# Producing the high and low halves of the transposed, modulated activations in `to_hT` from PSUM with both engines

A Trainium2 kernel in Tile, reviewed for correctness before it was run.

## The reference

~~~python
import math
import jax
import jax.numpy as jnp
from jax import lax
import numpy as np
D_MODEL = 1024
BATCH = 1
SEQ = 256
DEPTH = 2
CTX_LEN = 256
GRID_W = 64
N_EVEN = (DEPTH + 1) // 2
N_ODD = DEPTH // 2
ALPHA = (2.0 * DEPTH) ** 0.25
BETA = (8.0 * DEPTH) ** -0.25
N_MOD = 9
D_FF = 2816
LN_EPS = 1e-6
D_FOURIER = D_MODEL // 2
FOURIER_GROUPS = 8
D_HYENA = D_MODEL // 2
HY_ORDER = 2
HY_SHORT = 3
HY_EMB = 33
HY_HID = 64
HY_FAST_DECAY = 0.3
HY_SLOW_DECAY = 1.5
HY_TARGET = 1e-2
EV_IN = D_FOURIER + (HY_ORDER + 1) * D_HYENA
CHUNK = 64
GLA_HEADS = 4
GLA_DK = D_MODEL // 16
GLA_DV = D_MODEL // 8
GLA_RANK = 16
GLA_TAU = 16.0
D_GLA = GLA_HEADS * GLA_DV
HG_HEADS = 4
HG_D = 128
D_HG = HG_HEADS * HG_D
OD_SIZES = (GLA_HEADS * GLA_DK, GLA_HEADS * GLA_DK, D_GLA, D_GLA, GLA_RANK, GLA_RANK,
            D_HG, D_HG, D_HG, D_HG, D_HG)
OD_IN = sum(OD_SIZES)
kernel_name = 'hybrid_fourier_hyena_gla_hgrn2_prefix_dit'
def _split(p, sizes):
    idx = np.cumsum(np.array(sizes))[:-1].tolist()
    return jnp.split(p, idx, axis=-1)
def _ln(x):
    xf = x.astype(jnp.float32)
    mu = jnp.mean(xf, axis=-1, keepdims=True)
    var = jnp.mean(jnp.square(xf - mu), axis=-1, keepdims=True)
    return (xf - mu) * lax.rsqrt(var + LN_EPS)
def _modulate(x, shift, scale):
    return (_ln(x) * (1.0 + scale) + shift).astype(x.dtype)
def _post_ln(x, y, g, b):
    z = ALPHA * x.astype(jnp.float32) + y.astype(jnp.float32)
    return (_ln(z) * g + b).astype(x.dtype)
def _rms_heads(o, g):
    of = o.astype(jnp.float32)
    return of * lax.rsqrt(jnp.mean(jnp.square(of), axis=-1, keepdims=True) + LN_EPS) * g
def _ffn_sublayer(x, shift, scale, gate, w_in, w_out, g, b):
    a, u = jnp.split(_modulate(x, shift, scale) @ w_in, 2, axis=-1)
    y = (jax.nn.silu(a) * u) @ w_out
    return _post_ln(x, 0.5 * gate * y, g, b)
def _fourier_mix(a):
    B, L, C = a.shape
    ag = a.astype(jnp.float32).reshape(B, L, FOURIER_GROUPS, C // FOURIER_GROUPS)
    y = jnp.fft.fft2(ag, axes=(1, 3), norm='ortho').real
    return y.reshape(B, L, C).astype(a.dtype)
def _short_conv(u, w, b):
    up = jnp.pad(u, ((0, 0), (1, 1), (0, 0)))
    return up[:, :-2] * w[0] + up[:, 1:-1] * w[1] + up[:, 2:] * w[2] + b
def _hyena_filters(L, w1, b1, w2, b2, w3, freq):
    f32 = jnp.float32
    t = jnp.linspace(0.0, 1.0, L, dtype=f32)[:, None]
    bands = (HY_EMB - 1) // 2
    fr = jnp.linspace(1e-4, bands - 1, bands, dtype=f32)[None, :]
    idx = jnp.arange(L, dtype=f32)[:, None]
    w = 2.0 * math.pi * idx * fr / L
    z = jnp.concatenate([t, jnp.cos(w), -jnp.sin(w)], axis=-1)
    hdn = jnp.sin(freq * (z @ w1 + b1))
    hdn = jnp.sin(freq * (hdn @ w2 + b2))
    h = (hdn @ w3).astype(f32).reshape(L, 2, HY_ORDER, D_HYENA)
    deltas = jnp.abs(jnp.linspace(math.log(HY_TARGET) / HY_SLOW_DECAY,
                                  math.log(HY_TARGET) / HY_FAST_DECAY, D_HYENA, dtype=f32))
    h = h * jnp.exp(-t * deltas)[:, None, None, :]
    fwd, bwd = h[:, 0], h[:, 1]
    k = jnp.concatenate([fwd, jnp.zeros((1, HY_ORDER, D_HYENA), f32), jnp.flip(bwd[1:], axis=0)], axis=0)
    return k / (jnp.sum(jnp.abs(k), axis=0, keepdims=True) + 1e-6)
def _fft_conv(z, k):
    L = z.shape[1]
    Z = jnp.fft.rfft(z, n=2 * L, axis=1)
    K = jnp.fft.rfft(k, n=2 * L, axis=0)
    return jnp.fft.irfft(Z * K[None], n=2 * L, axis=1)[:, :L]
def _hyena(u, conv_w, conv_b, w1, b1, w2, b2, w3, freq, skip):
    L = u.shape[1]
    u = _short_conv(u, conv_w, conv_b)
    v, x1, x2 = jnp.split(u, 3, axis=-1)
    k = _hyena_filters(L, w1, b1, w2, b2, w3, freq)
    z = v.astype(jnp.float32)
    z = x1 * (_fft_conv(z, k[:, 0]) + z * skip[0])
    z = x2 * (_fft_conv(z, k[:, 1]) + z * skip[1])
    return z.astype(u.dtype)
def _even_mixer(h, w_in, w_out, conv_w, conv_b, w1, b1, w2, b2, w3, freq, skip):
    p = h @ w_in
    a, u = p[..., :D_FOURIER], p[..., D_FOURIER:]
    y = jnp.concatenate([_fourier_mix(a), _hyena(u, conv_w, conv_b, w1, b1, w2, b2, w3, freq, skip)], axis=-1)
    return y @ w_out
def _chunked_gla(q, k, v, g, s0):
    dt = v.dtype
    B, L, H, dk = q.shape
    dv = v.shape[-1]
    n = L // CHUNK
    blk = lambda a: a.astype(jnp.float32).reshape(B, n, CHUNK, H, a.shape[-1])
    q, k, v, g = blk(q), blk(k), blk(v), blk(g)
    G = jnp.cumsum(g, axis=2)
    G_last = G[:, :, -1:]
    q_in = q * jnp.exp(G)
    k_in = k * jnp.exp(-G)
    k_out = k * jnp.exp(G_last - G)
    att = jnp.einsum('bnihd,bnjhd->bnhij', q_in, k_in)
    upto_self = jnp.tril(jnp.ones((CHUNK, CHUNK), dtype=bool))
    att = jnp.where(upto_self, att, 0.0)
    o_intra = jnp.einsum('bnhij,bnjhv->bnihv', att, v)
    def step(S, inp):
        qc, kc, vc, dc = inp
        o = jnp.einsum('bihd,bhdv->bihv', qc, S)
        S = dc[..., None] * S + jnp.einsum('bjhd,bjhv->bhdv', kc, vc)
        return S, o
    xs = (jnp.moveaxis(q_in, 1, 0), jnp.moveaxis(k_out, 1, 0), jnp.moveaxis(v, 1, 0),
          jnp.moveaxis(jnp.exp(G_last[:, :, 0]), 1, 0))
    S, o_inter = lax.scan(step, s0.astype(jnp.float32), xs)
    o = o_intra + jnp.moveaxis(o_inter, 0, 1)
    return o.reshape(B, L, H, dv).astype(dt), S
def _final_state(k, v, g):
    G = jnp.cumsum(g.astype(jnp.float32), axis=1)
    w = jnp.exp(G[:, -1:] - G)
    return jnp.einsum('blhd,blhv->bhdv', k.astype(jnp.float32) * w, v.astype(jnp.float32))
def _flip(a):
    return jnp.flip(a, axis=1)
def _scan_two_way(lat, ctx, need_ctx_out):
    q, kf, gf, kb, gb, v = lat
    cq, ckf, cgf, ckb, cgb, cv = ctx
    B, _, H, dk = kf.shape
    dv = v.shape[-1]
    if need_ctx_out:
        s0 = jnp.zeros((B, H, dk, dv), jnp.float32)
        co_f, sf = _chunked_gla(cq, ckf, cv, cgf, s0)
        co_b, sb = _chunked_gla(_flip(cq), _flip(ckb), _flip(cv), _flip(cgb), s0)
        co = co_f + _flip(co_b)
    else:
        sf = _final_state(ckf, cv, cgf)
        sb = _final_state(_flip(ckb), _flip(cv), _flip(cgb))
        co = None
    o_f, _ = _chunked_gla(q, kf, v, gf, sf)
    o_b, _ = _chunked_gla(_flip(q), _flip(kb), _flip(v), _flip(gb), sb)
    return o_f + _flip(o_b), co
def _odd_mixer(h, hc, w_in, w_out, a_up, a_b, gla_g, lb, hg_g, need_ctx_out):
    B, L, _ = h.shape
    rows = L // GRID_W
    def to_col(a):
        return a.reshape((B, rows, GRID_W) + a.shape[2:]).swapaxes(1, 2).reshape(a.shape)
    def from_col(a):
        return a.reshape((B, GRID_W, rows) + a.shape[2:]).swapaxes(1, 2).reshape(a.shape)
    def features(u):
        lead = u.shape[:2]
        heads = lambda a, H: a.reshape(lead + (H, -1))
        qc, kc, vc, rc, af, ab, qd, ffl, fbl, idd, gd = _split(u @ w_in, OD_SIZES)
        q = heads(qc, GLA_HEADS) * (GLA_DK ** -0.5)
        k = heads(kc, GLA_HEADS)
        v = heads(vc, GLA_HEADS)
        gf = heads(jax.nn.log_sigmoid((af @ a_up[0] + a_b[0]).astype(jnp.float32)) / GLA_TAU, GLA_HEADS)
        gb = heads(jax.nn.log_sigmoid((ab @ a_up[1] + a_b[1]).astype(jnp.float32)) / GLA_TAU, GLA_HEADS)
        ff = lb + (1.0 - lb) * jax.nn.sigmoid(ffl.astype(jnp.float32))
        fb = lb + (1.0 - lb) * jax.nn.sigmoid(fbl.astype(jnp.float32))
        gla = (q, k, gf, k, gb, v)
        hg = (heads(qd, HG_HEADS), heads(1.0 - ff, HG_HEADS), heads(jnp.log(ff), HG_HEADS),
              heads(1.0 - fb, HG_HEADS), heads(jnp.log(fb), HG_HEADS), heads(idd, HG_HEADS))
        return gla, hg, heads(rc, GLA_HEADS), heads(gd, HG_HEADS)
    lat_gla, lat_hg, r, g = features(h)
    ctx_gla, ctx_hg, rc, gc = features(hc)
    o_gla, co_gla = _scan_two_way(lat_gla, ctx_gla, need_ctx_out)
    o_hg, co_hg = _scan_two_way(tuple(to_col(a) for a in lat_hg), ctx_hg, need_ctx_out)
    o_hg = from_col(o_hg)
    def readout(og, oh, r_, g_):
        yg = _rms_heads(og, gla_g) * jax.nn.silu(r_.astype(jnp.float32))
        yh = _rms_heads(oh.astype(jnp.float32) * jax.nn.sigmoid(g_.astype(jnp.float32)), hg_g)
        y = jnp.concatenate([yg.reshape(og.shape[:2] + (D_GLA,)), yh.reshape(oh.shape[:2] + (D_HG,))], axis=-1)
        return y.astype(h.dtype) @ w_out
    y = readout(o_gla, o_hg, r, g)
    yc = readout(co_gla, co_hg, rc, gc) if need_ctx_out else None
    return y, yc
def setup_inputs(seed: int = 0) -> dict:
    key = jax.random.key(seed)
    ks = iter(jax.random.split(key, 28))
    D = D_MODEL
    def nrm(shape, scale):
        return jax.random.normal(next(ks), shape, jnp.float32) * scale
    return {
        'x': nrm((BATCH, SEQ, D), 1.0),
        'c': nrm((BATCH, D), 1.0),
        'ctx': nrm((BATCH, CTX_LEN, D), 1.0),
        'c_ctx': nrm((D,), 1.0),
        'mod_w': nrm((DEPTH, D, N_MOD * D), D ** -0.5),
        'mod_b': nrm((DEPTH, N_MOD * D), 0.02),
        'ffn_w_in': nrm((DEPTH, 2, D, 2 * D_FF), D ** -0.5),
        'ffn_w_out': nrm((DEPTH, 2, D_FF, D), D_FF ** -0.5 * BETA),
        'ln_g': 1.0 + nrm((DEPTH, 3, D), 0.02),
        'ln_b': nrm((DEPTH, 3, D), 0.02),
        'ev_w_in': nrm((N_EVEN, D, EV_IN), D ** -0.5),
        'ev_w_out': nrm((N_EVEN, D_FOURIER + D_HYENA, D), (D_FOURIER + D_HYENA) ** -0.5 * BETA),
        'hy_conv_w': nrm((N_EVEN, HY_SHORT, 3 * D_HYENA), HY_SHORT ** -0.5),
        'hy_conv_b': nrm((N_EVEN, 3 * D_HYENA), 0.02),
        'hy_w1': nrm((N_EVEN, HY_EMB, HY_HID), HY_EMB ** -0.5),
        'hy_b1': nrm((N_EVEN, HY_HID), 0.02),
        'hy_w2': nrm((N_EVEN, HY_HID, HY_HID), HY_HID ** -0.5),
        'hy_b2': nrm((N_EVEN, HY_HID), 0.02),
        'hy_w3': nrm((N_EVEN, HY_HID, 2 * HY_ORDER * D_HYENA), HY_HID ** -0.5),
        'hy_freq': 1.0 + nrm((N_EVEN, HY_HID), 0.02),
        'hy_skip': nrm((N_EVEN, HY_ORDER, D_HYENA), 1.0),
        'od_w_in': nrm((N_ODD, D, OD_IN), D ** -0.5),
        'od_w_out': nrm((N_ODD, D_GLA + D_HG, D), (D_GLA + D_HG) ** -0.5 * BETA),
        'gla_a_up': nrm((N_ODD, 2, GLA_RANK, GLA_HEADS * GLA_DK), GLA_RANK ** -0.5),
        'gla_a_b': nrm((N_ODD, 2, GLA_HEADS * GLA_DK), 0.02),
        'gla_norm_g': 1.0 + nrm((N_ODD, GLA_DV), 0.02),
        'hg_lb': nrm((DEPTH, D_HG), 0.1),
        'hg_norm_g': 1.0 + nrm((N_ODD, HG_D), 0.02),
    }
def reference(x, c, ctx, c_ctx, mod_w, mod_b, ffn_w_in, ffn_w_out, ln_g, ln_b,
              ev_w_in, ev_w_out, hy_conv_w, hy_conv_b, hy_w1, hy_b1, hy_w2, hy_b2, hy_w3, hy_freq, hy_skip,
              od_w_in, od_w_out, gla_a_up, gla_a_b, gla_norm_g, hg_lb, hg_norm_g):
    B = x.shape[0]
    sm = jax.nn.softmax(hg_lb.astype(jnp.float32), axis=0)
    lower_bounds = jnp.cumsum(sm, axis=0) - sm[0]
    xc = ctx
    for i in range(DEPTH):
        last = i == DEPTH - 1
        odd = i % 2 == 1
        ctx_used = odd or not last
        j = i // 2
        m = (jax.nn.silu(c) @ mod_w[i] + mod_b[i]).reshape(B, N_MOD, 1, D_MODEL)
        mc = (jax.nn.silu(c_ctx) @ mod_w[i] + mod_b[i]).reshape(N_MOD, D_MODEL)
        x = _ffn_sublayer(x, m[:, 0], m[:, 1], m[:, 2], ffn_w_in[i, 0], ffn_w_out[i, 0], ln_g[i, 0], ln_b[i, 0])
        if ctx_used:
            xc = _ffn_sublayer(xc, mc[0], mc[1], mc[2], ffn_w_in[i, 0], ffn_w_out[i, 0], ln_g[i, 0], ln_b[i, 0])
        h = _modulate(x, m[:, 3], m[:, 4])
        if odd:
            hc = _modulate(xc, mc[3], mc[4])
            y, yc = _odd_mixer(h, hc, od_w_in[j], od_w_out[j], gla_a_up[j], gla_a_b[j], gla_norm_g[j],
                               lower_bounds[i], hg_norm_g[j], not last)
        else:
            ev = (ev_w_in[j], ev_w_out[j], hy_conv_w[j], hy_conv_b[j], hy_w1[j], hy_b1[j],
                  hy_w2[j], hy_b2[j], hy_w3[j], hy_freq[j], hy_skip[j])
            y = _even_mixer(h, *ev)
            yc = _even_mixer(_modulate(xc, mc[3], mc[4]), *ev) if not last else None
        x = _post_ln(x, m[:, 5] * y, ln_g[i, 1], ln_b[i, 1])
        x = _ffn_sublayer(x, m[:, 6], m[:, 7], m[:, 8], ffn_w_in[i, 1], ffn_w_out[i, 1], ln_g[i, 2], ln_b[i, 2])
        if not last:
            xc = _post_ln(xc, mc[5] * yc, ln_g[i, 1], ln_b[i, 1])
            xc = _ffn_sublayer(xc, mc[6], mc[7], mc[8], ffn_w_in[i, 1], ffn_w_out[i, 1], ln_g[i, 2], ln_b[i, 2])
    return x
_drawn_inputs = setup_inputs
def setup_inputs(seed=0):
    import zlib
    import numpy as np
    out = dict(_drawn_inputs(seed))
    spreads = {}
    factors = {'ctx': 2.955,
     'hy_conv_b': 6.292,
     'hy_b1': 8.0,
     'hy_b2': 8.0,
     'hy_freq': 8.0,
     'gla_a_b': 8.0,
     'gla_norm_g': 8.0,
     'hg_lb': 5.137,
     'hg_norm_g': 8.0}
    for name, (base, spread) in spreads.items():
        noise = np.random.default_rng([zlib.crc32(name.encode()), seed]).standard_normal(out[name].shape)
        drawn = base * np.exp(spread * noise) if base else spread * noise
        out[name] = jnp.asarray(drawn.astype(out[name].dtype))
    for name, factor in factors.items():
        out[name] = (out[name] * factor).astype(out[name].dtype)
    return out
~~~

## The kernel before

This version passed the check below.

Parts that the change does not touch are left out, as marked.

~~~python
from contextlib import ExitStack
import numpy as np
import concourse.bass as bass
import concourse.tile as tile
from concourse import mybir
from concourse._compat import with_exitstack
F32 = mybir.dt.float32
F32R = mybir.dt.float32r
BF16 = mybir.dt.bfloat16
I32 = mybir.dt.int32
AF = mybir.ActivationFunctionType
ALU = mybir.AluOpType
PSUM = bass.MemoryType.PSUM
DRAM = bass.MemoryType.DRAM
P = 128
D = 1024
KD = D // P
L = 256
NT = 4
T = 512
FF = 2816
KF = FF // P
ALPHA = 4.0 ** 0.25
EPS = 1e-6
MAGIC = 12582912.0
TWO_PI = 2.0 * np.pi
# ... lines 27 to 29 left out
PI_F = float(np.nextafter(np.float32(np.pi), np.float32(0)))
GATE_ROW = {(0, 2): 0, (0, 5): 1, (0, 8): 2, (1, 2): 3, (1, 5): 4, (1, 8): 5}
COL_OF = {0: 0, 1: 1, 3: 2, 4: 3, 6: 4, 7: 5}
class Stream:
    def __init__(self, nc, pool, tag, bufs, spare, ahead_load, ahead_split):
        self.nc, self.pool, self.tag, self.bufs, self.spare = nc, pool, tag, bufs, spare
        self.units = []
        self.raw, self.split = {}, {}
        self.n_load = self.n_split = self.pos = 0
        self.ahead_load, self.ahead_split = ahead_load, ahead_split
    def add(self, src, split=True, spare=False, pool=False):
        self.units.append((src, split, spare, pool))
    def load_to(self, i):
        while self.n_load <= min(i, len(self.units) - 1):
# ... lines 44 to 47 left out
            else:
                w = self.pool.tile([P, 1024], F32, tag=self.tag, name=f"{self.tag}{j}", bufs=self.bufs)
# ... lines 50 to 52 left out
    def split_to(self, i):
        while self.n_split <= min(i, len(self.units) - 1):
            j = self.n_split
            self.load_to(j + self.ahead_load)
            src, split, spare, pool = self.units[j]
            if split:
                w = self.raw.pop(j)
                if spare:
                    hi, lo = self.spare([P, 1024], F32R, "hi"), self.spare([P, 1024], F32R, "lo")
                else:
                    hi = self.pool.tile([P, 1024], F32R, tag="whi", name=f"whi{j}")
                    lo = self.pool.tile([P, 1024], F32R, tag="wlo", name=f"wlo{j}")
                self.nc.scalar.copy(hi, w)
                self.nc.vector.tensor_tensor(lo, w, hi.bitcast(F32), op=ALU.subtract)
                self.split[j] = (hi, lo)
            self.n_split += 1
    def split_spare(self, i):
        while self.n_split <= i and self.n_split < len(self.units) and self.units[self.n_split][2]:
            self.split_to(self.n_split)
    def get(self, limit=1 << 30):
# ... lines 73 to 75 left out
        self.pos += 1
        return self.split.pop(i) if self.units[i][1] else self.raw.pop(i)
G0 = {"qlh33": 1, "qlh41": 1, "qlh43": 1, "of11": 2, "m0e00": 1, "qot12": 1, "m0l10": 0, "c10s2": 3, "c00S3": 2, "c10l30": 0, "m1w1": 1, "qot01": 0, "of": 2, "c10l31": 0, "o3": 4, "qoo0": 0, "m0l30": 0, "qeo6": 1, "c00l11": 0, "c00d2": 5, "qot23": 0, "ex21": 1, "es000": 1, "qei9": 1, "m0k": 0, "m0v2": 1, "fp3": 0, "ec010": 0, "ez3": 0, "fp1": 0, "qei3": 1, "m0l00": 0, "m0l01": 0, "qeo4": 0, "qeh2": 0, "ec012": 0, "es013": 0, "ec113": 0, "ec002": 1, "ec112": 0, "m0w0": 0, "m0v3": 1, "ec000": 1, "qei10": 1, "m0w1": 1, "m0a": -2, "m0v1": 1, "es003": 1, "m0w3": 1, "qei0": 0, "m0v0": 1, "m0l11": 1, "qeh0": 1, "es102": 1, "es012": 0, "qei2": 0, "m0e01": 1, "ez0": 1, "m0e10": 1, "qeh3": 1, "es100": 0, "m0e11": 1, "ex23": 1, "m0w2": 0, "es001": 1, "m0t3": 5, "c10w3": 1, "m0t2": 3, "qoi6": 1, "q00o14": 1, "o2": 1, "c00s2": 2, "qot02": 1, "m0d3": 2, "o1": 2, "m0s0": 2, "c01l01": 1, "of10": 1, "c00t3": 0, "c10w0": 0, "qoi16": 1, "c01l00": 1, "m0S1": 3, "m1w0": 1, "c00t1": 3, "qoi9": 1, "ex13": 1, "qoo6": 0, "m1l00": 1, "m1e11": 1, "of02": 3, "qoo7": 1, "c01d3": 3, "qoi14": 0, "m0t0": 2, "m1k": 6, "m1l10": 0, "qoi10": 0, "qoo5": 0, "of13": 3, "m0S2": 2, "m1e10": 0, "ec003": 0, "c10l10": 1, "qei8": 0, "of03": 4, "c00S2": 2, "qot20": 0, "c10e00": 0, "c00d3": 4, "m1a": 4, "of01": 3, "qot03": 0, "m0A": 2, "c01t3": 2, "q10o12": 1, "ec100": 0, "q01h0": 1, "qoi7": 0, "c10w1": 1, "qoi13": 0, "qot11": 0, "c00l10": 0, "m0s3": 2, "c00t2": 0, "c00l31": 1, "of12": 3, "c01d0": 3, "m1t0": 3, "qei4": 1, "qot32": 1, "c00F": 1, "c01S2": 2, "m1e01": 0, "qot00": 1, "m1l11": 0, "m1e00": 1, "c01v2": 1, "ok1": 2, "qlh02": 0, "c01l10": 0, "qoi15": 0, "SPN": 5, "qot21": 1, "q00o19": 0, "c00A": 2, "qoi11": 0, "qoi8": 1, "m1d0": 3, "c01S3": 2, "m0s1": 3, "m1d1": 5, "m1s1": 2, "ok0": 4, "of00": 1, "Fc0": 0, "Fw0": 1, "Ftl10": 1, "Ftl21": 1, "Fw2": 0, "Ftl11": 0, "Fc1": 1, "Ffl11": 0, "Fab0": 0, "Fte30": 0, "FxT11": 1, "Fs20": 0, "Ffl01": 0, "es101": 1, "qei5": 0, "m0e31": 1, "c01b2": 0, "m0e21": 0, "c10e21": 0, "qoo4": 0, "qlh00": 1, "qoo3": 0}
G = {}
SEEN = {}
# ... lines 81 to 87 left out
FL = Flags()
ORDER = """
X M M h R h X M F F M M h M m M p0 M h R p0 M p0 X h W h p1 m p1 p0 f p1 X f f F m M m f M M f m M p1 M M f p0 p1 m m w m m f m R m m t00 w f R t00 F x x p2 p3 t10 t10 c f x p2 p3 x m p2 p2 m f m p3 t20 m m p2 f t20 f f x m p3 M w c x m m f t30 t30 f w m f f m m p3 m t01 t01 x x t31 t11 t21 x t11 t21 x t31 w x x d0 d0 f x x d2 R f x d1 d2 d2 R w x d1 d0 d3 d1
"""
EVEN = """
# ... lines 93 to 96 left out
def kernel_body(ctx: ExitStack, tc: tile.TileContext, a, out, stop=None):
    nc = tc.nc
    pe, act, dve, gp, sy = nc.tensor, nc.scalar, nc.vector, nc.gpsimd, nc.sync
    cp = ctx.enter_context(tc.tile_pool(name="cp", bufs=1))
    wp = ctx.enter_context(tc.tile_pool(name="wp", bufs=3))
    sp = ctx.enter_context(tc.tile_pool(name="sp", bufs=31))
    hp = ctx.enter_context(tc.tile_pool(name="hp", bufs=1))
    tp = ctx.enter_context(tc.tile_pool(name="tp", bufs=4))
    ps = ctx.enter_context(tc.tile_pool(name="ps", bufs=8, space=PSUM))
    dp = ctx.enter_context(tc.tile_pool(name="dp", bufs=1, space=DRAM))
    ctx.enter_context(tc.manual_schedule())
    count = [0]
    def S(shape, dt=F32, name="s"):
        count[0] += 1
        return sp.tile(shape, dt, tag="s", name=f"{name}{count[0]}")
    def H(shape, dt=F32, name="h"):
        count[0] += 1
        return tp.tile(shape, dt, tag="h", name=f"{name}{count[0]}", bufs=5)
    def Q(shape, name="q", dt=F32):
        count[0] += 1
        return tp.tile(shape, dt, tag="q", name=f"{name}{count[0]}", bufs=24)
    def PS(name="ps"):
        count[0] += 1
        return ps.tile([P, 512], F32, tag="ps", name=f"{name}{count[0]}")
# ... lines 121 to 163 left out
    ident = cp.tile([P, P], F32, name="ident")
    sel = cp.tile([P, 2, 4], F32, name="sel")
    modb = cp.tile([P, 2, 9, 2, 8], F32, name="modb")
    ones = cp.tile([P, P], F32, name="ones")
    mhalf = cp.tile([P, 1], F32, name="mhalf")
    modc = cp.tile([P, 2, 6, 2, 8], F32, name="modc")
    cst = cp.tile([P, 8, 32], F32, name="cst")
    cc = cp.tile([P, 8, 2], F32, name="cc")
    gate_d = dp.tile([6, 2, D], F32, name="gate_d")
    kf_d = dp.tile([2, 2, P, 2, 512], F32, name="kf_d")
    def split(dst_hi, dst_lo, src, lo_eng=None):
        act.copy(dst_hi, src)
        (lo_eng or dve).tensor_tensor(dst_lo, src, dst_hi.bitcast(F32), op=ALU.subtract)
    def rpow(dst, var, eps, scale=1.0):
        n = var.shape[-1]
        t = Q([P, n], name="rp")
        dve.tensor_scalar(t, var, scale, eps, op0=ALU.mult, op1=ALU.add)
        gp.tensor_tensor(dst, t, mhalf.to_broadcast([P, n]), op=ALU.pow)
    def mod_vec(l, m, cb):
        acc = Q([P, 2, 8], name="acc")
        for b in range(KD):
# ... lines 185 to 187 left out
            yield
        col = m in COL_OF
        v = modc[:, l, COL_OF[m]] if col else Q([P, 2, 8], name="gc")
        dve.scalar_tensor_tensor(v, acc, 1.0 if m in (1, 4, 7) else 0.0, modb[:, l, m], op0=ALU.add, op1=ALU.add)
        yield
        if not col:
            gates.append((l, m, v))
        elif gates:
# ... lines 196 to 198 left out
    def gate_row(l, m, v):
# ... lines 200 to 202 left out
        act.copy(gr, pg[0:16, 0:P])
        gp.dma_start(out=gate_d[GATE_ROW[l, m]].rearrange("s (f c) -> (s f) c", c=P), in_=gr)
    def mods(vecs):
        for l, m in vecs:
# ... lines 207 to 219 left out
    X = {}
    hT = {}
    def bcast(src, name):
        t = S([P, D], name=name)
        gp.dma_start(out=t, in_=src.to_broadcast([P, D]))
        return t
    def load_ln(ln, l, n, gate, streams=2):
# ... lines 227 to 241 left out
    def deviation(src, total, n, eps):
# ... lines 243 to 247 left out
        ss = Q([P, 1], name="ss")
        act.activation(H([P, D], BF16, "dev"), src, AF.Square, bias=nm, accum_out=ss)
        yield nm
        rstd = Q([P, 1], name="rstd")
        rpow(rstd, ss, eps, 1.0 / D)
        yield rstd
    def post_ln(t, y, gate, g, b, ax, eps, fine=False):
# ... lines 255 to 258 left out
        for h in range(2):
# ... lines 260 to 268 left out
            yield
        if not v1:
            mv = Q([P, 2], name="mv")
            dve.bn_aggr(mv, st)
# ... lines 273 to 275 left out
            x1 = S([P, D], name="x")
            dve.scalar_tensor_tensor(z, z, mv[:, 0:1], g, op0=ALU.subtract, op1=ALU.mult)
            yield
            if v2:
# ... lines 280 to 290 left out
        dve.scalar_tensor_tensor(x1, z, nm, g, op0=ALU.add, op1=ALU.mult)
        rstd = next(dev)
        yield
        if v2:
            total[t] = Q([P, 1], name="acc")
            dve.scalar_tensor_tensor(x1, x1, rstd, b, op0=ALU.mult, op1=ALU.add, accum_out=total[t])
        elif key[0] == "z":
            act.activation(x1, x1, AF.Copy, scale=rstd)
            gp.tensor_tensor(x1, x1, b, op=ALU.add)
        else:
            dve.scalar_tensor_tensor(x1, x1, rstd, b, op0=ALU.mult, op1=ALU.add)
        X[t] = x1
        yield
    total = {}
    key = ["s"]
    def norm(t, store):
        xn = S([P, D], name="xn")
        nb = Q([P, 1], name="nb")
        if t in total:
            dev = deviation(X[t], total.pop(t), 1, EPS)
            nm = next(dev)
            yield
            rstd = next(dev)
            yield
            dve.tensor_tensor(nb, nm, rstd, op=ALU.mult)
        else:
            mv = stats(X[t])
            yield
            rstd = Q([P, 1], name="rstd")
            rpow(rstd, mv[:, 1:2], EPS)
            yield
            dve.scalar_tensor_tensor(nb, mv[:, 0:1], -1.0, rstd, op0=ALU.mult, op1=ALU.mult)
        for h in range(2):
            c = slice(512 * h, 512 * h + 512)
            act.activation(xn[:, c], X[t][:, c], AF.Identity, bias=nb, scale=rstd)
        store[t] = xn
        yield
    def new_hT():
        t = hp.tile([P, KD, 2, T], F32R, tag="hT", name=f"hT{count[0]}")
        for k in range(KD):
            hT[k] = t[:, k]
        hT["all"] = t
    def transposed(g, xn):
        pt = PS("ptr")
        for i in range(4):
            pe.transpose(pt[:, P * i:P * i + P], xn[:, P * (4 * g + i):P * (4 * g + i) + P], ident)
        return pt
    def to_hT(t, g, xn, l, m, pt=None, eng=None):
        s = t // 2
        if pt is None:
            pt = transposed(g, xn)
            yield
        odd = (t + g) % 2
        if not eng:
            eng = g_(f"{key[0]}e{t}{g}", odd), g_(f"{key[0]}l{t}{g}", odd)
        hm = H([P, 4, P], name="hm")
        for i in range(4):
            k = 4 * g + i
            sc, sh = modc[:, l, COL_OF[m + 1], s, k:k + 1], modc[:, l, COL_OF[m], s, k:k + 1]
            if eng[0]:
                dve.tensor_scalar(hm[:, i], pt[:, P * i:P * i + P], sc, sh, op0=ALU.mult, op1=ALU.add)
            else:
                act.activation(hm[:, i], pt[:, P * i:P * i + P], AF.Identity, bias=sh, scale=sc)
        yield
        dst = hT["all"][:, 4 * g:4 * g + 4, :, P * t:P * t + P]
        split(dst[:, :, 0], dst[:, :, 1], hm, gp if eng[1] else dve)
        yield
    pend = {}
    def close(t, y, gate, g, b, ax, eps, nxt, late=False, fine=False):
        yield from post_ln(t, y, gate, g, b, ax, eps, fine)
        if nxt is None:
            return
        xn = {}
        yield from norm(t, xn)
        if "all" not in hT:
            new_hT()
        tr = zipped(to_hT(t, 0, xn[t], *nxt), to_hT(t, 1, xn[t], *nxt))
        if late:
            pend[t] = tr
        else:
            yield from tr
    def due(t):
        if t in pend:
            run(pend.pop(t))
    def mm3(o, wh, wl, xh, xl, start, stop):
        pe.matmul(o, lhsT=wh, rhs=xh, start=start, stop=False)
        pe.matmul(o, lhsT=wh, rhs=xl, start=False, stop=False)
        pe.matmul(o, lhsT=wl, rhs=xh, start=False, stop=stop)
    def fm_unit(o, view=lambda x: x):
        w = ws.get()
        for n, (a_, b_) in enumerate(((0, 0), (0, 1), (1, 0))):
            for k in range(KD):
                pe.matmul(o, lhsT=w[a_][:, P * k:P * k + P], rhs=view(hT[k][:, b_, :]), start=n + k == 0, stop=n == 2 and k == KD - 1)
    def tok_mm(y, w, lhs, k, t, nk):
        hh, hl = lhs(k, t)
        for h in range(2):
            c = slice(512 * h, 512 * h + 512)
            mm3(y[h], hh, hl, w[0][:, c], w[1][:, c], k == 0, k == nk - 1)
    def tok_out(lhs, nk, tiles, fill=None, tail=0, done=None, cuts=None, hmajor=False):
        cols = {t: [slice(0, 512), slice(512, 1024)] for t in tiles}
        if cuts:
            cols[tiles[-1]] = cuts
        y = {t: [PS("y")[:, 0:c.stop - c.start] for c in cols[t]] for t in tiles}
        def mm(t, w, k, i):
            hh, hl = lhs(k, t)
            c = cols[t][i]
            mm3(y[t][i], hh, hl, w[0][:, c], w[1][:, c], k == 0, k == nk - 1)
        def block(todo):
            for a_, b_ in ((0, 0), (1, 0), (0, 1)):
                for t, w, k, i in todo:
                    pe.matmul(y[t][i], lhsT=lhs(k, t)[a_], rhs=w[b_][:, cols[t][i]], start=k + a_ + b_ == 0, stop=k == nk - 1 and b_ == 1)
        for k in range(nk - tail):
            w = ws.get()
            block([(t, w, k, i) for t in tiles for i in range(len(cols[t]))])
            if fill:
                fill(k)
        held = {}
        last = ws.pos + tail
        limit = last
        while limit < len(ws.units) and ws.units[limit][2]:
            limit += 1
        ks = range(nk - tail, nk)
        for n, t in enumerate(tiles if tail else ()):
            nc_ = range(len(cols[t]))
            if not n and not hmajor:
                for i, k in enumerate(ks):
                    held[k] = ws.get(limit)
# ... lines 418 to 423 left out
            for i, (h, k) in enumerate([(h, k) for h in nc_ for k in ks] if n or hmajor else [(h, k) for k in ks for h in nc_]):
                if k not in held:
                    held[k] = ws.get(limit)
                mm(t, held[k], k, h)
# ... lines 428 to 432 left out
    def tm_mm(y, w, kp, t):
        for kk in range(2):
            k = 2 * kp + kk
            c = slice(512 * kk, 512 * kk + 512)
            x = hT[k][:, :, P * t:P * t + P]
            for n in range(2):
                pe.matmul(y, lhsT=x[:, n], rhs=w[0][:, c], start=n + k == 0, stop=False)
        for kk in range(2):
            k = 2 * kp + kk
            pe.matmul(y, lhsT=hT[k][:, 0, P * t:P * t + P], rhs=w[1][:, 512 * kk:512 * kk + 512], start=False, stop=k == KD - 1)
    def tm_head(tiles, done, n=1):
        w = {}
# ... lines 445 to 447 left out
        for t in tiles:
# ... lines 449 to 456 left out
            for v in range(12 * n):
                p_, u = divmod(v, 4 * n)
                if u not in w:
                    w[u] = ws.get(limit)
                for kk in range(2):
                    k = 2 * (u % 4) + kk
                    pe.matmul(y[u // 4], lhsT=hT[k][:, order[p_][0], P * t:P * t + P], rhs=w[u][order[p_][1]][:, 512 * kk:512 * kk + 512],
                              start=p_ == 0 and k == 0, stop=p_ == 2 and k == KD - 1)
                if v % 3 < 2:
# ... lines 466 to 482 left out
    def warm(n):
        wm = PS("wm")
        for _ in range(n):
            pe.matmul(wm[:, 0:P], lhsT=ones, rhs=ones, start=True, stop=True)
    def to_features(dst, pairs, h):
        yield
        pt = PS("pt")
# ... lines 490 to 492 left out
        for n, b in enumerate(pairs):
            split(b[:, :, 0, dst], b[:, :, 1, dst], pt[:, 256 * n:256 * n + 256].rearrange("p (k t) -> p k t", k=2))
        yield
    TAIL = 6
# ... lines 497 to 505 left out
    def ffn(l, i, extra=(), head=None):
# ... lines 507 to 514 left out
        for f in range(2, KF):
# ... lines 516 to 531 left out
            for s in range(2):
                h = hs[s][f // 2][:, f % 2]
                split(h[:, 0], h[:, 1], sa[:, L * s:L * s + L], gp)
        return hs
    def ffn_close(l, i, hs, nxt):
# ... lines 537 to 548 left out
        def closing(t, y, late=False):
            g, b, gates = ln
            return close(t, y, gates[t // 2], g, b, 2 * ALPHA, 4 * EPS, nxt, late, not late)
        y = tok_out(lhs, KF, (0, 1), fill)
        flush()
        hT.clear()
        k0 = key[0] = f"c{l}{i}"
        bg.append(alternate(closing(0, y[0]), closing(1, y[1])))
# ... lines 557 to 577 left out
    cw = cp.tile([P, 12, 4], F32, name="cw")
    def load_consts(src, name):
# ... lines 580 to 586 left out
        t = S([P, m, 2, 2, n], F32R, name=name)
        split(t[:, :, 0], t[:, :, 1], r)
        yield t
    def sin_layer(dst, pin, bias, freq):
        v = H([dst.shape[0], L], name="sv")
        dve.tensor_scalar(v, pin, bias, freq, op0=ALU.add, op1=ALU.mult)
        n = H([dst.shape[0], L], name="sn")
        yield
        dve.tensor_scalar(n, v, 1.0 / TWO_PI, MAGIC, op0=ALU.mult, op1=ALU.add)
# ... lines 596 to 599 left out
        dve.tensor_scalar(v, v, PI_F, -PI_F, op0=ALU.min, op1=ALU.max)
        act.activation(dst, v, AF.Sin)
        yield
    def filter_operands():
# ... lines 604 to 626 left out
    def spectrum(o, hd, w3, win, cs, skip, T=None):
        early, T = T is not None, T or S
        sd, ab, s2 = [], [], []
        def lin(tt):
# ... lines 631 to 643 left out
        def product(c, e):
            pk = PS("pk")
            mm3(pk, cs[:, c, 0, e], cs[:, c, 1, e], sd[e][0][:, c], sd[e][1][:, c], True, True)
            return pk
        def scale():
            pr = PS("pr")
            for j in range(4):
# ... lines 651 to 659 left out
        for tt in range(2):
# ... lines 661 to 666 left out
            if tt == 0:
                gp.memset(fb[0:1, 1], 0.0)
            yield
            s2.append(T([P, 2, 512], name="s2"))
            ab.append(T([P, 2, 512], name="ab"))
            (gp if not early or FL.get(f"s2{tt}", 1) else dve).tensor_tensor(s2[tt][:, 1], fb[:, 0], fb[:, 1], op=ALU.subtract)
            dve.tensor_tensor(s2[tt][:, 0], fb[:, 0], fb[:, 1], op=ALU.add)
            if early and FL.get(f"ab{tt}", 1):
# ... lines 675 to 682 left out
            for c in range(2):
                split(sd[tt][0][:, c], sd[tt][1][:, c], s2[tt][:, c], (gp if FL.get(f"fl{tt}{c}", c) else dve) if early else (gp if c else dve))
            yield
        if not early:
            yield
            pn = norm1()
# ... lines 689 to 702 left out
        else:
            for _ in range(3):
                yield
        rs = scale()
        yield
        for c, e in todo:
            pk = pks.pop((c, e), None) or product(c, e)
            if e == 0:
                kk = T([P, 2, 512], name="kk")
                dve.tensor_tensor(kk[:, 0], pk, rs, op=ALU.mult)
                if c == 0:
                    gp.tensor_tensor(kk[:, 0], kk[:, 0], skip()[:, o], op=ALU.add)
            else:
                dve.tensor_tensor(kk[:, 1], pk, rs, op=ALU.mult)
# ... lines 717 to 721 left out
    def combine(o, c, kk):
        d = H([P, 512], name="kd")
        gp.tensor_tensor(d, *((kk[:, 1], kk[:, 0]) if c else (kk[:, 0], kk[:, 1])), op=ALU.subtract)
        sy.dma_start(out=kf_d[o, c, :, 1], in_=d)
        yield
        gp.tensor_tensor(kk[:, 0], kk[:, 0], kk[:, 1], op=ALU.add)
        sy.dma_start(out=kf_d[o, c, :, 0], in_=kk[:, 0])
        yield
# ... lines 730 to 743 left out
    def even_mixer():
# ... lines 745 to 748 left out
        def done_a(t, y):
            at[t] = S([P, 2, 512], F32R, name="at")
            split(at[t][:, 0], at[t][:, 1], y)
        tm_head(range(NT), done_a)
        def conv(g):
            for i in range(4):
# ... lines 755 to 760 left out
                u = pair[:, i % 2].rearrange("p (s t) -> p s t", s=2)
                act.activation(u, pv, AF.Identity, bias=w[:, 3:4], scale=w[:, 1:2])
                dve.scalar_tensor_tensor(u[:, :, :-1], pv[:, :, 1:], w[:, 2:3], u[:, :, :-1], op0=ALU.mult, op1=ALU.add)
                dve.scalar_tensor_tensor(u[:, :, 1:], pv[:, :, :-1], w[:, 0:1], u[:, :, 1:], op0=ALU.mult, op1=ALU.add)
# ... lines 765 to 796 left out
        def forward(o, s):
            zc = []
            for c in range(2):
# ... lines 800 to 806 left out
                p, q = pz[1], t[:, 0]
                dve.tensor_tensor(t[:, 1], *((p, q) if c else (q, p)), op=ALU.subtract)
                dve.tensor_tensor(q, q, p, op=ALU.add)
                zc.append(t)
# ... lines 811 to 816 left out
            dve.tensor_tensor(t1, zs, ki, op=ALU.mult)
            dve.tensor_tensor(y0, y0, t1, op=ALU.subtract)
            yield
            dve.tensor_tensor(zc, zc, ki, op=ALU.mult)
# ... lines 821 to 824 left out
            ys[o, s] = []
            for n, (yy, op) in enumerate(((y0, ALU.add), (zc, ALU.subtract), (y0, ALU.subtract), (zc, ALU.add))):
                if n % 2 == 0:
                    ys[o, s].append(S([P, 2, 512], name="yf"))
# ... lines 829 to 849 left out
        def over_tokens(s):
            for f in range(4):
                if f not in pq:
                    pq[f] = S([P, 2, 2, L], F32R, name="pq")
                pp = PS("pp")[:, 0:L]
                for tt in range(2):
                    w, m = at[2 * s + tt][:, :, P * f:P * f + P], con["four_t"]
                    mm3(pp, w[:, 0], w[:, 1], m[:, 0, 0, tt], m[:, 0, 1, tt], tt == 0, tt == 1)
                split(pq[f][:, 0, s], pq[f][:, 1, s], pp)
                if f == 3:
                    at.pop(2 * s), at.pop(2 * s + 1)
                yield
        def over_channels():
            M = 129
            for f in range(4):
# ... lines 865 to 873 left out
                act.copy(y[:, :, 0:M], pa[:, :, 0:M])
                dve.tensor_tensor(y[:, :, :128:-1], y[:, :, 1:128], pb[:, :, 1:], op=ALU.subtract)
                dve.tensor_tensor(y[:, :, 1:128], y[:, :, 1:128], pb[:, :, 1:], op=ALU.add)
                yield
        def fourier():
            for f in range(4):
                split(hT[f][:, 0], hT[f][:, 1], yr[f // 2][:, f % 2])
                yield
        def to_yt(s):
            for g in range(2):
# ... lines 884 to 888 left out
                yield
                y = hT["all"][:, 4 + 2 * g:6 + 2 * g, :, L * s:L * s + L]
                y = y.rearrange("p k c (i e) -> p k c e i", e=2)
                split(y[:, :, 0], y[:, :, 1], pt.rearrange("p (f e i) -> p f e i", f=2, e=2))
                yield
        def renew():
            hT.clear()
            new_hT()
            yield
# ... lines 898 to 909 left out
        def go(order):
            for n in order:
                next(gens[n], None)
                yield
        before, after = EVEN.split("|")
        run(go(before.split()))
        return go(after.split())
    lbc = cp.tile([P, 4, 2], F32, name="lbc")
    lbb = cp.tile([P, 2, 4], F32, name="lbb")
    def lower_bound():
# ... lines 920 to 923 left out
        for i in range(2):
            dve.tensor_tensor(e[:, i], b[:, i], mx, op=ALU.subtract)
        act.activation(e, e, AF.Exp)
        sm = Q([P, 4], name="sm")
# ... lines 928 to 932 left out
        dve.tensor_tensor(lb, e[:, 0], e[:, 1], op=ALU.add)
        dve.tensor_tensor(lb, lb, e[:, 0], op=ALU.subtract)
        dve.tensor_scalar(lbc[:, :, 1], lb, -0.5, 0.5, op0=ALU.mult, op1=ALU.add)
        dve.tensor_tensor(lbc[:, :, 0], lb, lbc[:, :, 1], op=ALU.add)
# ... lines 937 to 945 left out
    def odd_mixer():
# ... lines 947 to 961 left out
        F = [[None] * 3, [None] * 3]
        K = [[None] * 3, [None] * 3]
        G = [[None] * 3, [None] * 3]
        q = [None] * 3
        V = [{}, {}]
        def fm_lat(n):
            o = PS("ql")[:, 0:L]
            w = ws.get()
            for m, (a_, b_) in enumerate(((0, 0), (1, 0), (0, 1))):
                for k in range(KD):
                    pe.matmul(o, lhsT=w[a_][:, P * k:P * k + P], rhs=hT[k][:, b_, 0:L], start=m + k == 0, stop=m == 2 and k == KD - 1)
            step(n)
            return o
# ... lines 975 to 984 left out
        for i in range(2):
            o = fm_lat(2)
            act.activation(q[0][:, i], o, AF.Copy, scale=0.125)
            due(3)
        az = []
        for i in range(2):
            z = S([P, 2, 512], name="az")
            gp.memset(z, 0.0)
            az.append(z)
        pab = PS("pab")
        w = ws.get()
        for n in range(2):
            for k in range(KD):
                j = k % 4
                pe.matmul(pab[32 * j:32 * j + 32, :], lhsT=w[:, P * k:P * k + 32], rhs=hT[k][:, n, :].bitcast(F32),
                          start=n == 0 and k < 4, stop=n == 1 and k >= 4, tile_position=(0, 32 * j))
        ab = H([P, T], name="ab")
        act.copy(ab, pab)
        E, U = [], []
        def gla_exp():
            for d in range(2):
                xb = S([P, 2, T], name="xb")
                for f in range(2):
                    pg = PS("pg")
                    pe.matmul(pg, lhsT=aup[:, d, P * f:P * f + P], rhs=ab, start=True, stop=True)
                    act.activation(xb[:, f], pg, AF.Identity, bias=ab_c[:, d, f:f + 1])
                    yield
                t = F[d][0] = S([P, 2, T], name="fg")
                dve.tensor_scalar_min(t, xb, 0.0)
                dve.scalar_tensor_tensor(xb, t, 2.0, xb, op0=ALU.mult, op1=ALU.subtract)
                E.append(xb)
                yield
            for d in range(2):
# ... lines 1018 to 1020 left out
                dve.tensor_scalar_add(u, E[d], 1.0)
                dve.scalar_tensor_tensor(E[d], u, 1.0, E[d], op0=ALU.subtract, op1=ALU.subtract)
                U.append(u)
                yield
                gp.tensor_tensor(F[d][0], F[d][0], E[d], op=ALU.add)
                yield
            E.clear()
        def gla_log(d):
            act.activation(U[d], U[d], AF.Ln)
            yield
            dve.tensor_tensor(F[d][0], F[d][0], U[d], op=ALU.subtract)
            yield
            gp.tensor_scalar(F[d][0], F[d][0], 1.0 / 16.0, 0.0, op0=ALU.mult, op1=ALU.add)
            U[d] = None
            yield
# ... lines 1036 to 1050 left out
        for d in range(2):
            for i in range(4):
# ... lines 1053 to 1059 left out
                ff, kk = F[d][j][:, i % 2], K[d][j][:, i % 2]
                act.activation(scan_view(ff[:, 0:L]), raster(pf[:, 0:L]), AF.Tanh, scale=0.5)
                act.activation(ff[:, L:], pf[:, L:], AF.Tanh, scale=0.5)
                dve.tensor_scalar(ff, ff, lbc[:, i, 1:2], lbc[:, i, 0:1], op0=ALU.mult, op1=ALU.add)
                gp.tensor_scalar(kk, ff, -1.0, 1.0, op0=ALU.mult, op1=ALU.add)
        flush()
        bg.extend([zipped(log_scan(0, j), log_scan(1, j)) for j in (1, 2)])
# ... lines 1067 to 1074 left out
        QK, XX, KC, DT, ST = {}, {}, {}, {}, {}
        turn = [0]
        def operands(d, j):
# ... lines 1078 to 1087 left out
            act.activation(e[:, 0], gl, AF.Exp)
            act.activation(e[:, 1], gl, AF.Exp, scale=-1.0)
            w = S([P, 1024], name="w")
            m = w[:, 0:256].rearrange("p (f a i) -> p f a i", f=2, a=2)
            m2 = w[:, 256:384].rearrange("p (f i) -> p f i", f=2)
            ec = w[:, 512:1024].rearrange("p (f t) -> p f t", f=2)
            dve.tensor_tensor(m, last(gl, c0).to_broadcast([P, 2, 2, 64]), chv(gl, c0), op=ALU.subtract)
            dve.tensor_tensor(m2, last(gl, c1)[:, :, tb].to_broadcast([P, 2, 64]), chv(gl, c1)[:, :, tb], op=ALU.subtract)
            yield
            act.activation(w[:, 0:384], w[:, 0:384], AF.Exp)
            lc = 511 if d == 0 else 256
            for f in range(2):
                act.activation(ec[:, f], g[:, f, L:], AF.Exp, bias=g[:, f, lc:lc + 1], scale=-1.0)
            qk = S([P, 2, 2, L], name="qk")
            dve.tensor_tensor(qk[:, 0], qt, e[:, 0], op=ALU.mult)
            dve.tensor_tensor(qk[:, 1], kl, e[:, 1], op=ALU.mult)
            yield
            xx = S([P, 2, 2, L], name="xx")
            gp.tensor_copy(chv(xx[:, 0], c0), chv(qk[:, 0], c0))
            gp.tensor_copy(chv(xx[:, 1], c1), chv(qk[:, 1], c1))
            dve.tensor_tensor(chv(xx[:, 0], c1), chv(qk[:, 0], c1), last(e[:, 0], c0).to_broadcast([P, 2, 2, 64]), op=ALU.mult)
            dve.tensor_tensor(chv(xx[:, 1], c0), chv(kl, c0), m, op=ALU.mult)
# ... lines 1110 to 1196 left out
        def tm_group(tiles, n):
# ... lines 1198 to 1203 left out
            return y
        def permute(dst, src):
            for r in range(4):
                for w in range(2):
                    p0 = 64 * (r % 2) + 32 * w
                    sy.dma_start(out=dst[r:P:4, w, :], in_=src[p0:p0 + 32, r // 2, :])
        bg.extend([zipped(operands(0, j), operands(1, j)) for j in (1, 2)])
        y = tm_group(range(NT), 1)
# ... lines 1212 to 1218 left out
        OG = S([P, 2, 512], name="OG")
        OH = S([P, 2, 512], name="OH")
# ... lines 1221 to 1231 left out
        for n, g in enumerate(("gla_norm_g", "hg_norm_g")):
            gp.dma_start(out=gn[:, n], in_=a[g].to_broadcast([P, P]))
        def norm_heads(o, tt, gain):
            sq = H([P, 512], name="sq")
# ... lines 1236 to 1253 left out
        for t in range(2):
            act.copy(gg[:, t], y[t])
        gq = S([P, 2, 512], name="gp")
        permute(gq, gg)
        def hg_gate(tt):
            act.activation(gq[:, tt], gq[:, tt], AF.Tanh, scale=0.5)
            yield
            dve.tensor_scalar(gq[:, tt], gq[:, tt], 0.5, 0.5, op0=ALU.mult, op1=ALU.add)
# ... lines 1262 to 1267 left out
        for t in range(2):
            y = PS("rc")
            for kp in range(4):
                if kp not in w:
                    w[kp] = ws.get()
                tm_mm(y, w[kp], kp, t)
# ... lines 1274 to 1279 left out
        w.clear()
        hT.clear()
        new_hT()
        def to_yt(k, o):
            for f in range(2):
                pt = PS("pt")
                for tt in range(2):
                    pe.transpose(pt[:, P * tt:P * tt + P], o[:, tt, P * (k + f):P * (k + f) + P], ident)
                yh, yl = hT[k + f][:, 0, 0:L], hT[k + f][:, 1, 0:L]
                act.copy(raster(yh), scan_view(pt[:, 0:L]))
                dve.tensor_tensor(raster(yl), scan_view(pt[:, 0:L]), raster(yh).bitcast(F32), op=ALU.subtract)
                yield
        def og_yt(t):
            pt = PS("pt")
            for f in range(4):
                pe.transpose(pt[:, P * f:P * f + P], OG[:, t, P * f:P * f + P], ident)
            y = hT["all"][:, 4:8, :, P * t:P * t + P]
            split(y[:, :, 0], y[:, :, 1], pt.rearrange("p (f t) -> p f t", f=4))
            yield
        flush()
# ... lines 1300 to 1307 left out
    def ffn_lat(l, i):
# ... lines 1309 to 1340 left out
        def final(t, y):
# ... lines 1342 to 1364 left out
            for h in range(2):
                c = slice(512 * h, 512 * h + 512)
                dve.scalar_tensor_tensor(z[:, c], z[:, c], mv[:, 0:1], g[:, c], op0=ALU.subtract, op1=ALU.mult)
            yield
            for h in range(2):
# ... lines 1370 to 1382 left out
    def mixer_close(l, tiles, nxt):
# ... lines 1384 to 1386 left out
        def lhs(k, t):
            return hT[k][:, 0, P * t:P * t + P], hT[k][:, 1, P * t:P * t + P]
        def done(t, y):
            seen["y"] = t
            if t == tiles[-1]:
                if not l:
                    ws.split_spare(ws.pos + g_(f"{k0}a", 3))
                flush()
            elif not l:
                ws.split_spare(ws.pos + g_(f"{k0}A{t}", 0))
            if t != tiles[-1]:
# ... lines 1398 to 1402 left out
        def fill(k):
            step(g_(f"{k0}s", 2))
            if l and "y" not in seen:
                ws.split_to(first + (4, 5, 7, 8, 9, 10, 11, 11)[k])
            if k == g_(f"{k0}k", 5) and older:
# ... lines 1408 to 1411 left out
    def dump_hT():
        for k in range(KD):
            o = H([P, T], name="o")
            dve.tensor_tensor(o, hT[k][:, 0].bitcast(F32), hT[k][:, 1].bitcast(F32), op=ALU.add)
            sy.dma_start(out=out[k], in_=o)
    def dump_X():
        for t in range(NT):
            sy.dma_start(out=out[t], in_=X[t])
    sy.dma_start(out=cc, in_=a["c_cols"])
    gp.memset(cst, 0.0)
    dve.memset(mhalf, -0.5)
    dve.memset(ones, 1.0)
# ... lines 1424 to 1448 left out
    def first_mods():
        for h in range(2):
            for m in range(2):
# ... lines 1452 to 1464 left out
                pe.matmul(pt[:, 0:8], lhsT=rr, rhs=sel.rearrange("p s j -> p (s j)"), start=True, stop=True)
                dve.scalar_tensor_tensor(modc[:, 0, COL_OF[m], :, 4 * h:4 * h + 4], pt[:, 0:8].rearrange("p (s j) -> p s j", s=2),
                                         float(m), modb[:, 0, m, :, 4 * h:4 * h + 4], op0=ALU.add, op1=ALU.add)
                yield
# ... lines 1469 to 1474 left out
    def W(shape, name):
        count[0] += 1
        tag = {"fb": "whi", "s2": "wlo", "ab": "wlo", "kk": "whi"}[name]
        return wp.tile(shape, F32, tag=tag, name=f"{name}{count[0]}")
# ... lines 1479 to 1486 left out
    def split_cs():
        for i in range(2):
            split(cs[:, i, 0], cs[:, i, 1], con["dft"][:, i], gp if FL.get(f"c{i}", 1) else dve)
            yield
    def split_w():
# ... lines 1492 to 1523 left out
    def go(order):
        for n in order:
            next(gens[n], None)
    order = ORDER.split()
    go(order[:order.index("x")])
    def head(tiles, done):
# ... lines 1530 to 1546 left out
        return gens["d3"]
    if stop == "hT":
        flush()
        for t in range(NT):
# ... lines 1551 to 1585 left out
def lay_out(inputs):
# ... lines 1587 to 1652 left out
    o["gla_up"] = np.tile(up, (4, 1, 1))
# ... lines 1654 to 1663 left out
def build(nc, arrays, out_shape, stop=None):
    aps = {n: nc.dram_tensor(f"in_{n}_dram", v.shape, mybir.dt.from_np(v.dtype), kind="ExternalInput").ap()
           for n, v in arrays.items()}
    out = nc.dram_tensor("out_0_dram", out_shape, F32, kind="ExternalOutput").ap()
# ... lines 1668 to 1678 left out
~~~

## The change

The change shortens the path from a transposed PSUM tile to the high/low float32r pair that the matmuls read. The high half is now written straight into `hT` from PSUM by one engine, and the full-precision copy `hm` is computed from the same PSUM tile by the other, the roles alternating with the group `g`. The low half is then `hm` minus the high half, so the separate ScalarE copy out of `hm` disappears. The work is cut into three generator steps so that other work can be interleaved.

~~~diff
--- before.py
+++ after.py
@@ -342,19 +342,23 @@
             yield
         odd = (t + g) % 2
         if not eng:
             eng = g_(f"{key[0]}e{t}{g}", odd), g_(f"{key[0]}l{t}{g}", odd)
+        dst = hT["all"][:, 4 * g:4 * g + 4, :, P * t:P * t + P]
+        def modulated(o, on_dve):
+            for i in range(4):
+                k = 4 * g + i
+                sc, sh = modc[:, l, COL_OF[m + 1], s, k:k + 1], modc[:, l, COL_OF[m], s, k:k + 1]
+                if on_dve:
+                    dve.tensor_scalar(o[:, i], pt[:, P * i:P * i + P], sc, sh, op0=ALU.mult, op1=ALU.add)
+                else:
+                    act.activation(o[:, i], pt[:, P * i:P * i + P], AF.Identity, bias=sh, scale=sc)
+        modulated(dst[:, :, 0], g)
+        yield
         hm = H([P, 4, P], name="hm")
-        for i in range(4):
-            k = 4 * g + i
-            sc, sh = modc[:, l, COL_OF[m + 1], s, k:k + 1], modc[:, l, COL_OF[m], s, k:k + 1]
-            if eng[0]:
-                dve.tensor_scalar(hm[:, i], pt[:, P * i:P * i + P], sc, sh, op0=ALU.mult, op1=ALU.add)
-            else:
-                act.activation(hm[:, i], pt[:, P * i:P * i + P], AF.Identity, bias=sh, scale=sc)
-        yield
-        dst = hT["all"][:, 4 * g:4 * g + 4, :, P * t:P * t + P]
-        split(dst[:, :, 0], dst[:, :, 1], hm, gp if eng[1] else dve)
+        modulated(hm, not g)
+        yield
+        (gp if eng[1] else dve).tensor_tensor(dst[:, :, 1], hm, dst[:, :, 0].bitcast(F32), op=ALU.subtract)
         yield
     pend = {}
     def close(t, y, gate, g, b, ax, eps, nxt, late=False, fine=False):
         yield from post_ln(t, y, gate, g, b, ax, eps, fine)
~~~

## The check

The check is the build for the chip, then a run in the instruction-level simulator with its race detector on. The run must end, and the outputs must be finite and agree with the reference within bounds. The ways it can end:

A. it passes
B. a data race: two accesses to the same memory (SBUF, PSUM or DRAM) that nothing orders, a PSUM bank conflict among them
C. a semaphore race: a wait that different increments can meet, or an increment or clear that is not ordered with a wait and can change what the wait sees
D. deadlock or hang: instructions wait on each other for ever, whether the build finds the cycle, the simulator stops, or the run times out
E. NaN or inf turns up in an output or on the way
F. wrong values: finite, but they differ from the reference by more than the check allows
G. a read of memory that was never written or still holds another tile's data, or an access out of bounds
H. the build refuses the kernel: no space, an operand or instruction that the hardware rules do not allow, or a check of the builder such as low-precision accumulation
I. the chip stops the program with an error

## The review, before the run

**Generator step counts (highest risk).** With `pt` supplied, the old `to_hT` had two steps. The first wrote `hm`, and the second ran `split(dst[:, :, 0], dst[:, :, 1], hm, ...)`. The new one has three: high half, `hm`, low half.

Callers that drain the generator do not care. `close` uses `yield from tr`, `due` uses `run(pend.pop(t))`, and `flush()` empties the background work.

The opening is different. It is driven by the literal `ORDER` string through `next(gens[n], None)`, one step per token. Counting tokens gives exactly two each for `t00`, `t10`, `t20`, `t30`, `t01`, `t11`, `t21` and `t31`. Each `p0`..`p3` appears five times, which fits three steps of `norm` plus two transposes.

The signature `to_hT(t, g, xn, l, m, pt=None, eng=None)`, with flags such as `Fte30` and `Ftl10` in `G0`, fits the `t` generators being `to_hT` with `pt` and `eng` given. If `pt` were None, two steps would never have reached `split` in the old version, and that version passed.

The diff leaves `ORDER` unchanged. The second `t00` now stops after `modulated(hm, not g)`. The last step, `tensor_tensor(dst[:, :, 1], hm, dst[:, :, 0].bitcast(F32), op=ALU.subtract)`, is left suspended for all eight (t, g) pairs.

A later drain in omitted code would probably come too late. The `x` steps follow the second `t` tokens directly (`t00 F x x`, `t01 t01 x x`), and those look like the first FFN matmuls.

**What is then read.** `fm_unit` uses `((0, 0), (0, 1), (1, 0))`, so its second pass reads `hT[k][:, 1]` over all tokens. `hT` comes from pool `hp` with `bufs=1`, and this is its first use, so no earlier data lies in those bytes. SBUF that was never written holds NaN in the simulator. The product is NaN, and it passes through the FFN and the layer norm into every later value.

**PSUM reads by two engines.** ScalarE and VectorE now both read `pt` with no data dependency between them. The transposes precede both as tracked writes, and Tile tracks accesses per bank and orders same-bank pairs. No race is expected.

**PSUM lifetime.** `pt` is now held until the second step instead of the first. There are eight banks. Where `pt` comes from `transposed`, its bank may be held beside the accumulators of the matmuls. A slot deadlock at build is possible, but the visible code does not show all eight banks held.

**`h` slots.** `hm` is allocated one step later and still lives across one yield. Its demand on the five slots keeps the same span.

**Numerics.** ScalarE applies scale and bias as a fused operation with one rounding, while VectorE does a multiply and then an add. The high half and `hm` may therefore differ by an ulp before rounding. The low half is `hm - hi` against the stored high half, so the pair still sums to `hm`. This is safe.

**Types and shapes.** `dst[:, i, 0]` is a [128, 128] float32r slice and `hm[:, i]` matches it in shape. VectorE already writes float32r low halves through `tensor_tensor`. A `tensor_scalar` writing float32r from PSUM is a new form here but an ordinary one. GpSimd reads only SBUF (`hm` and `dst`). `eng[0]` becomes unused, which is harmless.

**Least trusted place:** the third yield in `to_hT` against the paired `tXX` tokens in `ORDER`. The remaining doubt is whether the simulator reports the NaN or the unwritten read. As described, it fills such memory with NaN and refuses only bytes of an earlier tile, so NaN is the likelier first symptom.

Chances: A 17%, B 3%, C 1%, D 9%, E 43%, F 4%, G 19%, H 4%, I 0%.

Forecast: E.

## The result

The version read memory that it had not written, or went out of bounds.

~~~text
RuntimeError: Attempt to read data for sbuf tensor hT3_104 (id: 19) accessed memory that's uninitialized
~~~

## The repair

A later version passed the same check. Against the failing version:

~~~diff
--- before.py
+++ after.py
@@ -331,38 +331,40 @@
             hT[k] = t[:, k]
         hT["all"] = t
     def transposed(g, xn):
         pt = PS("ptr")
         for i in range(4):
             pe.transpose(pt[:, P * i:P * i + P], xn[:, P * (4 * g + i):P * (4 * g + i) + P], ident)
         return pt
     def to_hT(t, g, xn, l, m, pt=None, eng=None):
         s = t // 2
-        if pt is None:
+        given = pt is not None
+        if not given:
             pt = transposed(g, xn)
             yield
         odd = (t + g) % 2
         if not eng:
             eng = g_(f"{key[0]}e{t}{g}", odd), g_(f"{key[0]}l{t}{g}", odd)
         dst = hT["all"][:, 4 * g:4 * g + 4, :, P * t:P * t + P]
         def modulated(o, on_dve):
             for i in range(4):
                 k = 4 * g + i
                 sc, sh = modc[:, l, COL_OF[m + 1], s, k:k + 1], modc[:, l, COL_OF[m], s, k:k + 1]
                 if on_dve:
                     dve.tensor_scalar(o[:, i], pt[:, P * i:P * i + P], sc, sh, op0=ALU.mult, op1=ALU.add)
                 else:
                     act.activation(o[:, i], pt[:, P * i:P * i + P], AF.Identity, bias=sh, scale=sc)
         modulated(dst[:, :, 0], g)
         yield
         hm = H([P, 4, P], name="hm")
         modulated(hm, not g)
-        yield
+        if not given:
+            yield
         (gp if eng[1] else dve).tensor_tensor(dst[:, :, 1], hm, dst[:, :, 0].bitcast(F32), op=ALU.subtract)
         yield
     pend = {}
     def close(t, y, gate, g, b, ax, eps, nxt, late=False, fine=False):
         yield from post_ln(t, y, gate, g, b, ax, eps, fine)
         if nxt is None:
             return
         xn = {}
         yield from norm(t, xn)
~~~

## Which parts matter

Each of these was run through the same check:

- only the part of the repair at lines 340 to 340 (from `if pt is None:`) of the failing version: read memory that it had not written, or went out of bounds, as before

## Why

The fault is the third `yield` added to `to_hT`, together with step counts that are written as literals elsewhere.

Before the change, a call with `pt` supplied took two steps. The first wrote `hm`. The second ran `split(dst[:, :, 0], dst[:, :, 1], hm, ...)`, which wrote both halves. After the change the same call takes three steps:

- the first runs `modulated(dst[:, :, 0], g)`, the high half;
- the second runs `modulated(hm, not g)`;
- the third runs the `tensor_tensor(dst[:, :, 1], hm, dst[:, :, 0].bitcast(F32), op=ALU.subtract)`, the only write of the low half in `to_hT`.

The opening is driven by `ORDER`: the printed `go` makes one `next(gens[n], None)` per token up to the first `x`, which takes in both `t00` tokens; the code that takes the later tokens is left out. Each of the tokens `t00` to `t31` stands there exactly twice, and the change did not touch that string. A `to_hT` call with `pt` given is therefore left suspended after `modulated(hm, not g)`.

Emission then goes on to instructions that read the low half of `hT`. No earlier instruction writes those bytes, so there is nothing for Tile to make the reader wait on. The tool reports a read of uninitialized memory on a tile named `hT3_104`, without saying which half. The name comes from `name=f"hT{count[0]}"`. If the 3 is the counter, only three counted tiles had been made by then, so this is the first `hT` of the kernel, which agrees with the opening. The `_104` is not explained by the code shown.

The repair keeps the new arithmetic and restores the old step count. `if not given:` before the second-to-last `yield` lets a call with `pt` run the `hm` pass and the subtraction in one step. Two tokens then emit all three stages.

`given = pt is not None` has to be taken before `pt = transposed(g, xn)`, because afterwards `pt` is never None. The change at `if pt is None:` only introduces that name and leaves the step count alone. Run by itself it failed as before. What cures the fault is therefore the conditional `yield`. It could not be run alone, since it needs `given`.

This is a cure and not a silencing: the low half is written before it is read, and the version passed the whole check.

Calls without `pt` keep the extra step in the repaired version. In `close` the steps are passed by `yield from tr` to whatever drives `close`, or taken by `run(pend.pop(t))` in `due`; the repaired version passed with the extra step there. The engine split by `g`, the unused `eng[0]` and the numerics play no part, since the repair leaves them as they were.

The evidence does not settle which instruction made the reported read, nor which of the low-half blocks it hit. The definitions behind the `t` and `x` tokens are left out. It also does not settle whether the suspended steps would have been drained later. A third token for each `t` in `ORDER`, placed before the readers, should serve as well; not run.

## On a chip

The harm would be real, judging by the code alone: the subtraction that fills the low half is not issued before the matmuls that use it, so they would multiply whatever bytes lie in that part of SBUF. The result is likely to be wrong or non-finite values; nothing shown states what those bytes would hold or that the chip would report it.

## The review in hindsight

The review found the cause: it counted two tokens per `t` generator against three steps and named the unwritten low half. It then chose E where the result is G. The deciding step was "As described, it fills such memory with NaN and refuses only bytes of an earlier tile, so NaN is the likelier first symptom." Nothing in the kernel could confirm that the tool lets such a read through; it refused the read itself, before any NaN could travel. The review had marked this as its remaining doubt.

One detail was loose. It used `fm_unit` as the reader, but one `fm_unit` call runs over all `KD` blocks of `hT`, including those the `t01` to `t31` tokens write. The first `x` tokens come when only `t00` has run, so they cannot be complete `fm_unit` calls on this tile. The order of tokens in `ORDER` shows that. It does not change the diagnosis.

## What to carry to other kernels

When a change adds or moves a `yield` in a generator, find every place that advances it and separate those that drain it from those that take a fixed number of steps. A literal schedule such as `ORDER`, driven by `next(gen, None)`, drops a surplus step without a word, and the last step can be the one that writes the result, as here. When the last write of a tile may be missing, ask first who reads those bytes: this simulator stopped at the uninitialized read itself, ahead of any bad value in an output.
